# A change to a kernel

A Trainium2 kernel in raw Bass. Each change is traced through the code before it is run; then its result is given, and at the end why.

## The inputs

From the reference program:

~~~python
D_MODEL = 2048
BATCH = 1
SEQ = 256
DEPTH = 1
BLOCK = 128
N_BRANCH = 4
BRANCH_W = D_MODEL // 4
A_HEADS = 4
A_HD = BRANCH_W // (2 * A_HEADS)
B_WIDTH = BRANCH_W
B_BLOCKS = 8
B_CONV = 4
B_C = 8.0
C_HEADS = 4
C_HD = BRANCH_W // C_HEADS
D_HEADS = 8
D_KV = 2
D_GROUP = D_HEADS // D_KV
D_HD = BRANCH_W // D_HEADS
WINDOW = 128
D_FF = -(-8 * D_MODEL // (3 * 256)) * 256
IN_SIZES = (
    2 * A_HEADS * A_HD, 2 * A_HEADS * A_HD, 2 * A_HEADS * A_HD,
    B_WIDTH, B_WIDTH,
    C_HEADS * C_HD, C_HEADS * C_HD, C_HEADS * C_HD, C_HEADS,
    D_HEADS * D_HD, D_KV * D_HD, D_KV * D_HD,
    N_BRANCH * D_MODEL,
)
IN_COLS = sum(IN_SIZES)
RMS_EPS = 1e-6
NEG_INF = -1e30
HEAD_DIM = 128
N_MEM = 256
GRID_W = 64
DIL_PAIRS = ((128, 1), (512, 4), (2048, 16))
A_HEADS_PER_GROUP = 2
A_HEADS_2 = A_HEADS_PER_GROUP * len(DIL_PAIRS)
A_BLOCK = 64
B_Q_HEADS = 6
B_KV_HEADS = 2
B_QBLOCK = 128
ROPE_THETA = 10000.0
N_BRANCH_2 = 3
REL_BUCKETS = 32
REL_MAX_DIST = 1024
def setup_inputs(seed=0):
    out = dict(first_inputs(seed))
    for name, value in second_inputs(seed + 1).items():
        if name != "x":
            out[name + "_2"] = value
    return out
def setup_inputs(seed=0):
    import zlib
    import numpy as np
    out = dict(_drawn_inputs(seed))
    spreads = {}
    factors = {'b_gate': 8.0,
     'diff_lk1': 3.684,
     'diff_lq2': 3.863,
     'diff_subln': 5.655,
     'lru_ba': 8.0,
     'lru_bx': 8.0,
     'swa_sinks': 8.0,
     'norm_ffn': 3.802,
     'g_mix_2': 5.373,
     'g_qa_2': 8.0,
     'g_ka_2': 8.0,
     'g_qb_2': 8.0,
     'g_kb_2': 8.0,
     'g_mem_2': 8.0,
     'g_qc_2': 8.0,
     'g_kc_2': 8.0,
     'g_ffn_2': 8.0}
    for name, (base, spread) in spreads.items():
        noise = np.random.default_rng([zlib.crc32(name.encode()), seed]).standard_normal(out[name].shape)
        drawn = base * np.exp(spread * noise) if base else spread * noise
        out[name] = jnp.asarray(drawn.astype(out[name].dtype))
    for name, factor in factors.items():
        out[name] = (out[name] * factor).astype(out[name].dtype)
    return out
~~~

## The kernel

This version passes the check below. Parts that the changes do not touch are left out, as marked.

~~~python
import math
from contextlib import ExitStack
import numpy as np
import concourse.bass as bass
from concourse import mybir
F32 = mybir.dt.float32
F32R = mybir.dt.float32r
BF16 = mybir.dt.bfloat16
ALU = mybir.AluOpType
ACT = mybir.ActivationFunctionType
AX = mybir.AxisListType.X
P = 128
SEQ = 256
D = 2048
KT = D // P
BW = 512
NB = D // BW
D_FF = 5632
FF_PARTS = (6, 5)
CHUNK_KT = 4
HALF_KT = 2
RAW_SLOTS, PART_SLOTS = 3, 4
AHEAD = 3
# ... lines 24 to 26 left out
KB = 1024
SPANS = ((0, P), (P, 3 * P))
class Block:
    def __init__(self, label, name, b, k0, kn, cols, left, frees=1):
        self.label, self.name, self.b, self.k0, self.kn, self.cols = label, name, b, k0, kn, cols
        self.left, self.frees = left, frees
def stream_plan():
    full = lambda label, name, b, left, **kw: Block(label, name, b, 0, KT, BW, left, **kw)
    plan = [full(f"keep{b}", "w_in", b, "u") for b in range(5)]
# ... lines 36 to 42 left out
    def ffn(mark, gate, up, down, left):
        blocks, block = [], 0
# ... lines 45 to 54 left out
    for n, (y, tiles) in enumerate((("y_cross", 4), ("y_gqa", 6), ("y_dil", 2))):
# ... lines 56 to 63 left out
        self.blocks = stream_plan()
        self.at = {b.label: i for i, b in enumerate(self.blocks)}
        self.chunks, self.halves, self.last_half = [], [], []
# ... lines 67 to 81 left out
class Lanes:
    def __init__(self):
        self.movers, self.tasks, self.made, self.took = [], [], {}, []
    def step(self):
        for lane in (self.movers, self.tasks):
            while lane:
                piece = lane[0]
                if piece[2] > 0:
                    piece[2] -= 1
                    piece[3] += 1
                    break
                try:
                    piece[2] = (next(piece[1]) or 1) - 1
                    piece[3] += 1
                    break
                except StopIteration:
                    lane.remove(piece)
                    self.took.append((piece[0], piece[3]))
    def active(self, name):
        return any(piece[0] == name for lane in (self.movers, self.tasks) for piece in lane)
    def finish(self, name):
        while self.active(name):
            self.step()
    def mover(self, name, part):
        self.movers.append([name, part, 0, 0])
    def task(self, name, part):
        self.tasks.append([name, part, 0, 0])
# ... lines 109 to 113 left out
    def until(self, left, k):
        while self.made.get((left, k), 0) < parts_of(left):
            assert self.movers or self.tasks, (left, k)
            self.step()
# ... lines 118 to 150 left out
ROTATE = Steps("lo_a", "lo_b", "lo", "hi_a", "hi_b", "hi")
HEAD_RUNS = {"kc": [("kc", 0, 0, 4)], "qc": [("qc", 0, 0, 4)], "qb": [("qb", 0, 0, 4)],
             "kb": [("qb", 4, 0, 2), ("kb", 0, 2, 4)], "a0": [("qa", 0, 0, 4)],
# ... lines 154 to 159 stand in the diff
    return 2 if left == "y_dil" else 1
def turn_steps(j, left):
    return 2 if j == NB - 1 and left in ("m", "m2", "v", "v2") else 4
def walk(plan, lanes, stream, evacuate, part):
    def mover(name, *args):
        lanes.mover(name, part(name.split(":")[0], *args))
    def task(name, *args):
        lanes.task(name, part(name.split(":")[0], *args))
# ... lines 168 to 186 left out
    def residual(blocks, kind, left=None, gain=None):
# ... lines 188 to 194 left out
    def ffn(mark, left, gain):
        block = 0
        for half, n in enumerate(FF_PARTS):
            for j in range(n):
                gate, up = plan[f"{mark}gate{block + j}"], plan[f"{mark}up{block + j}"]
                stream(gate)
                if j:
                    lanes.finish(f"hidden_move:{mark}{half}{j - 1}")
                evacuate("ffn_gate", gate, mark, block + j)
                stream(up)
                evacuate("ffn_up", up, gate, mark, block + j)
                mover(f"hidden_move:{mark}{half}{j}", up, f"{mark}hidden{half}", j, block + j)
            last = half == len(FF_PARTS) - 1
# ... lines 208 to 217 stand in the diff
            stream(plan["keep_misc"])
# ... lines 219 to 226 stand in the diff
            task("lru")
        if b == 5:
            task("win")
    task("fox")
    mixing("", 4, ("lru", "diff", "win", "fox"))
    residual([f"out{j}" for j in range(NB)], "out", "v", 1)
    soon("ffn_rows:f1", "f1", at=1)
    task("memory")
# ... lines 235 to 260 left out
class Memory:
    def __init__(self, nc, ctx):
        self.nc = nc
        self.at = (nc.sbuf_base + 31) // 32 * 32
        x, raw = self.region(16 * KB), self.region(RAW_SLOTS * 8 * KB)
        hi, lo = self.region(PART_SLOTS * 4 * KB), self.region(PART_SLOTS * 4 * KB)
        u, r, q = self.region(32 * KB), self.region(48 * KB), self.region(48 * KB)
        spot = self.spot
        self.resid = spot("resid", x, 0, [2, D])
        self.raw = spot("raw", raw, 0, [RAW_SLOTS, CHUNK_KT * BW])
        self.w_hi = spot("w_hi", hi, 0, [PART_SLOTS, HALF_KT * BW], F32R)
        self.w_lo = spot("w_lo", lo, 0, [PART_SLOTS, HALF_KT * BW], F32R)
        self.ident, self.diag_mask = self.small("ident", [P]), self.small("diag_mask", [P])
        self.ones, self.junk = self.small("ones", [SEQ]), self.small("junk", [BW], BF16)
# ... lines 275 to 284 left out
        self.left = {}
        for name, base, kb, tiles in (("u", u, 0, KT), ("v", u, 0, KT), ("u2", u, 0, KT), ("v2", u, 0, KT),
                                      ("m", r, 0, KT), ("m2", r, 0, KT), ("f1hidden0", r, 0, 24),
                                      ("f1hidden1", r, 0, 24), ("f2hidden0", r, 0, 24), ("f2hidden1", r, 0, 24),
                                      ("mem", q, 8, KT), ("y_lru", q, 24, 4), ("y_diff", q, 32, 4),
                                      ("y_win", q, 40, 4), ("y_fox", r, 40, 4), ("y_cross", q, 36, 4),
                                      ("y_gqa", q, 24, 6), ("y_dil", q, 44, 2)):
# ... lines 292 to 301 left out
        self.keep = (self.lxT, self.lgT, self.aqT, self.akT, self.av, self.dqT, self.cqT, self.ckT, self.cv)
# ... lines 303 to 311 left out
        self.work, self.work2, self.xc = (spot("lru_work", q, 16, [4, SEQ]), spot("lru_work2", q, 20, [4, SEQ]),
                                          spot("xc", q, 24, [4, SEQ]))
        self.gate = [spot(f"gate{i}", q, 4 * i, [2, BW]) for i in range(2)]
        self.mixed = spot("mixed", q, 8, [2, D])
# ... lines 316 to 322 stand in the diff
        self.dest = {"qa": spot("qaT", r, 0, [6, SEQ]), "ka": spot("kaT", r, 6, [6, SEQ]),
                     "qb": spot("qbT", r, 18, [6, SEQ]), "kb": spot("kbT", r, 24, [2, SEQ]),
                     "qc": spot("qcT", r, 28, [4, SEQ]), "kc": spot("kcT", r, 32, [4, SEQ])}
# ... lines 326 to 353 left out
        self.bank = [ctx.enter_context(nc.psum_tensor(f"misc{i}", [P, BW], F32)) for i in range(4)]
# ... lines 355 to 357 left out
    def spot(self, name, base, kb, shape, dtype=F32):
        return self.nc.alloc_sbuf_tensor_at(name, [P, *shape], dtype, offset=base + int(kb * KB))
# ... lines 360 to 366 left out
    def stage_of(self, heads):
        return self.stage_m if heads == "kc" else self.stage[(HEADS.index(heads) + 1) % 2]
# ... lines 369 to 377 stand in the diff
    "x_squares", "q_scales", "keep_turned",
    "lru_dve", "lru_pe", "lru_act", "lam_landed", "diff_pe", "diff_dve", "diff_act", "diff_squares", "diff_root",
    "win_pe", "win_dve", "win_act", "fox_pe", "fox_dve", "fox_act", "sums_stored", "sums_landed",
    "bias_landed0", "bias_landed1", "gate_tanh", "mixed_added", "ffn_tanh", "ffn_scales", "v_squares", "u2_squares", "v2_squares",
    "mem_landed", "mem_squares", "gain12_done", "q_gain_done",
    "onehots_landed", "bias_rows_summed", "bias_rows_copied", "bias_rows_stored", "bias_spread",
# ... lines 384 to 390 stand in the diff
def columns_of(view, j):
    return view[:, j * BW:(j + 1) * BW]
def sync_program(e, m, s, plan, dram, out):
    def load_chunk(c):
        name, b, k, n, cols = plan.chunks[c]
        if c >= RAW_SLOTS:
            e.wait_ge(s["w_lo_done"], plan.last_half[c - RAW_SLOTS] + 1)
# ... lines 398 to 414 stand in the diff
        e.wait_ge(s["token0_done"], j + 1)
        e.dma_start(columns_of(out[0], j), columns_of(m.resid[:, 0, :], j)).then_inc(s["tokens_stored"], 16)
        e.wait_ge(s[f"acc_freed{b.slot}"], b.after)
        e.dma_start(columns_of(out[1], j), columns_of(m.resid[:, 1, :], j)).then_inc(s["tokens_stored"], 16)
    e.wait_ge(s["tokens_stored"], 16 * 2 * NB)
def pool_program(e, m, s, dram):
    scaled = [0]
    def inverse_root(o, squares, n, done):
        scaled[0] += 1
        e.tensor_scalar(o, squares, 1.0 / n, EPS, ALU.mult, ALU.add).then_inc(s["pool_scaled"], 1)
        e.wait_ge(s["pool_scaled"], scaled[0])
# ... lines 426 to 433 left out
    e.memset(m.ones[:, :], 1.0).then_inc(s["filled"], 1)
    e.memset(m.minus_half[:, :], -0.5).then_inc(s["filled"], 1)
    e.wait_ge(s["filled"], 2)
# ... lines 437 to 442 stand in the diff
                     ("table", m.table[0:32, :]),
                     ("lru_gate_w", m.gate_w[:, :, :])):
        e.dma_start(to, dram[name]).then_inc(s["consts_landed"], 16)
    e.dma_start(m.sink_rows[:, :], dram["sinks"].partition_broadcast(P)).then_inc(s["consts_landed"], 16)
    e.dma_start(m.lam_vec[:, :, :].rearrange("p a b -> p (a b)"), dram["lam_vectors"].partition_broadcast(P)).then_inc(
# ... lines 448 to 453 left out
    e.dma_start(dram["scratch_sums"], m.cfT[0:4, :]).then_inc(s["sums_stored"], 16)
    e.wait_ge(s["sums_stored"], 16)
    e.dma_start(m.sums_all[:, :, :].rearrange("p a b -> p (a b)"),
                dram["scratch_sums"].rearrange("a b -> (a b)").unsqueeze(0).partition_broadcast(P)).then_inc(
        s["sums_landed"], 16)
    row_root(1, m.row_scale["f1"][0])
    for j in range(NB):
        if j:
            e.wait_ge(s["mem_lo"], CHUNK_KT * j)
            e.wait_ge(s["mem_squares"], 2 * j)
        e.dma_start(m.memT[:, :, :], dram["memT"][:, CHUNK_KT * j:CHUNK_KT * (j + 1), :]).then_inc(s["mem_landed"], 16)
        for t in range(2):
            e.dma_start(m.mem_in[:, t, :], columns_of(dram["mem"][t], j)).then_inc(s["mem_landed"], 16)
    row_root(2, m.r_mem)
    def final_row(j):
        e.dma_start(m.final_row[j % 2][:, :],
                    dram["norm_final"][0:1, j * BW:(j + 1) * BW].partition_broadcast(P)).then_inc(
            s[f"final_row_landed{j % 2}"], 16)
    e.wait_ge(s["mem_lo"], KT)
    e.dma_start(m.onehots[0:33, :, :], dram["c_onehots"].rearrange("g p c -> p g c")).then_inc(s["onehots_landed"], 16)
    for g in range(3):
        e.wait_ge(s["bias_rows_copied"], g + 1)
        e.dma_start(dram["scratch_rows"][2 * g:2 * g + 2, :], m.bias_rows[0:2, :]).then_inc(s["bias_rows_stored"], 16)
        e.wait_ge(s["bias_rows_stored"], 16 * (g + 1))
        for h in (2 * g, 2 * g + 1):
            e.dma_start(dram["scratch_bias"][h], dram["scratch_rows"][h:h + 1, :].partition_broadcast(P)).then_inc(
# ... lines 480 to 484 left out
    e.dma_start(m.rope[:, :, :, :], dram["c_rope"]).then_inc(s["rope_landed"], 16)
    e.dma_start(m.head_gain_rows[:, :, :].rearrange("p a b -> p (a b)"),
                dram["head_gain_rows"].partition_broadcast(P)).then_inc(s["rope_landed"], 16)
# ... lines 488 to 496 left out
    for i in range(4):
        hh, qt = divmod(i, 2)
        if i >= 2:
            e.wait_ge(s["dil_pe"], DIL_PE("turn1", i - 2))
        for g in range(3):
            rows = dram["scratch_bias"][2 * g + hh]
# ... lines 503 to 505 left out
def tensor_program(e, m, s, plan):
    lanes = Lanes()
    ready, seen = {}, {}
    bank_free = [None] * 4
    turn = {"task": 0, "moved": 0}
    head_ready = {}
    def need(pair):
        sem, value = pair
        if seen.get(sem, 0) < value:
            seen[sem] = value
            e.wait_ge(s[sem], value)
    def freed(b):
        return (f"acc_freed{b.slot}", b.after)
    def task_bank():
        i = 2 + turn["task"] % 2
        turn["task"] += 1
        if bank_free[i]:
            need(bank_free[i])
        return i, m.bank[i]
    def matmul(o, w, x, start=True, stop=True):
        return e.matmul(o, w, x, start=start, stop=stop, skip_group_check=True)
    def transposes(o, tiles, done):
        need(("ident_landed", 16))
# ... lines 529 to 534 stand in the diff
        v = m.acc[b.slot]
# ... lines 536 to 547 stand in the diff
                for t in range(2):
                    o = v[:, t, 0:b.cols]
                    mm = matmul(o, tile(lhi, t), whi, first, last)
                    mm = matmul(o, tile(lhi, t), wlo, False, last)
                    mm = matmul(o, tile(llo, t), whi, False, last)
            mm.then_inc(s["half_read"], 1)
            lanes.step()
    def evacuate(kind, b, *more):
        pass
    def moved(left, j):
        yield turn_steps(j, left)
        turn["moved"] += 1
        tiles = range(4 * j, 4 * j + 4)
        lanes.wrote(left, tiles)
# ... lines 562 to 578 stand in the diff
        yield 1 + 4 + 3 + 16 + 1
        for n in range(4):
            i, bank = task_bank()
            need(("consts_landed", 16 * 10))
            need(("lru_dve", LRU_DVE("conv33")))
# ... lines 584 to 593 left out
    def paired_scores(o, q, k, done):
        for qt, (a, b) in enumerate(SPANS):
            for n in range(2):
                rows = slice(64 * n, 64 * n + 64)
                mm = matmul(o[n][:, a:b], q[rows, qt * P:(qt + 1) * P], k[rows, 0:b - a], qt == 0)
        mm.then_inc(s[done], 1)
    def banded_scores(o, q, k, done):
        for qt, (a, b) in enumerate(SPANS):
            mm = matmul(o[:, a:b], q[:, qt * P:(qt + 1) * P], k[:, 0:b - a], qt == 0)
        mm.then_inc(s[done], 1)
# ... lines 604 to 607 left out
    def diff():
# ... lines 609 to 636 left out
    def win():
        i, bank = task_bank()
# ... lines 639 to 642 left out
        for j in range(4):
# ... lines 644 to 658 left out
            for kv in range(2):
                rows = slice(64 * kv, 64 * kv + 64)
                mm = banded_av(bank[rows, :], m.dv, m.probT[kv], rows)
# ... lines 662 to 665 left out
    def fox():
        i, bank = task_bank()
# ... lines 668 to 693 left out
    def gate_tanh(b, q):
# ... lines 695 to 729 left out
        yield 12 if name in ("qb", "kb") else 7
        for kind, _, _, _ in HEAD_RUNS[name]:
            head_ready[kind] = ("heads_done", HEADS.index(name) + 1)
    def dense(name, n_heads, group, norms):
# ... lines 734 to 739 left out
        for h in range(n_heads):
# ... lines 741 to 745 left out
            for qt in range(2):
                mm = matmul(bank[:, qt * SEQ:(qt + 1) * SEQ], m.dest[kind][:, h, qt * P:(qt + 1) * P],
                            m.dest[keys][:, kv, :], qt == 0)
            mm.then_inc(s[f"{name}_pe"], 1)
# ... lines 750 to 766 left out
    def dil():
# ... lines 768 to 770 left out
        for n in range(4):
            hh, qt = divmod(n, 2)
            for g in range(3):
# ... lines 774 to 776 left out
                matmul(bank[:, 0:SEQ], m.dest["qa"][:, 2 * g + hh, qt * P:(qt + 1) * P],
                       m.dest["ka"][:, 2 * g + hh, :]).then_inc(s["dil_pe"], 1)
# ... lines 779 to 785 left out
                transposes(bank, [tile(flat, 3 * half + a) for a in range(3)], "dil_pe")
# ... lines 787 to 791 left out
            need(freed(plan["in2_4"]))
            for a in range(6):
                g, st = divmod(a, 2)
                mm = matmul(bank[:, 0:P], m.va[:, st, (2 * g + hh) * P:(2 * g + hh + 1) * P],
                            m.probdT[n % 2][:, g, st, :], a == 0, a == 5)
            mm.then_inc(s["dil_pe"], 1)
            yield
# ... lines 799 to 805 stand in the diff
    walk(plan, lanes, stream, evacuate, lambda name, *args: work[name](*args))
    return lanes.took
def scalar_program(e, m, s, plan, dram):
    lanes = Lanes()
    turn = {"moved": 0, "split": 0, "junk": None, "head_squares": 0}
    def activate(o, a, func, **kw):
        return e.activation(o, a, func, **kw)
    def scaled(o, a, scale):
        return e.activation(o, a, ACT.Copy, scale=scale)
    def square_sum(a, o, done, value):
        if turn["junk"]:
            e.wait_ge(s[turn["junk"][0]], turn["junk"][1])
# ... lines 818 to 829 stand in the diff
            e.activation(m.w_hi[:, n % PART_SLOTS, 0:HALF_KT * cols],
                         m.raw[:, c % RAW_SLOTS, o * cols:(o + HALF_KT) * cols], ACT.Copy).then_inc(s["w_hi_done"], 1)
            turn["split"] += 1
    def bias_in(b, q):
        assert not lanes.active("lru")
# ... lines 835 to 853 left out
    def evacuate(kind, b, *more):
        v = m.acc[b.slot]
        freed = s[f"acc_freed{b.slot}"]
        if kind == "keep":
            n = more[0]
            to, scale = m.keep[n], {2: m.r_q64, 5: m.r_q64, 6: m.r_q128}.get(n, m.r_mix)
            e.wait_ge(s["half_read"], b.done)
# ... lines 861 to 869 left out
            scaled(to[:, 1, :], v[:, 1, :], scale[:, 1:2]).then_inc(freed, 1)
        elif kind == "keep_misc":
            e.wait_ge(s["half_read"], b.done)
            e.wait_ge(s["filled"], 4)
# ... lines 874 to 879 left out
        elif kind == "scaled_gate":
            q = more[0]
            e.wait_ge(s["half_read"], b.done)
# ... lines 883 to 892 left out
        elif kind == "ffn_gate":
            mark, i = more
            half_r = m.row_scale[mark][1]
            e.wait_ge(s["half_read"], b.done)
            if i == 0:
                e.wait_ge(s["ffn_scales"], 2 if mark == "f1" else 4)
            e.wait_ge(s["moved_lo"], turn["moved"])
# ... lines 900 to 902 left out
        elif kind == "heads":
            name = more[0]
            row_scale = m.r_mem if name == "mem0" else m.r12
            e.wait_ge(s["half_read"], b.done)
# ... lines 907 to 914 left out
        elif kind == "values":
# ... lines 916 to 919 left out
            e.wait_ge(s["half_read"], b.done)
# ... lines 921 to 924 left out
    def moved(left, j, turned, gain=None):
        yield turn_steps(j, left)
        turn["moved"] += 1
        hi = m.left[left][0]
        e.wait_ge(s["moved_turned"], turn["moved"])
        if gain is None:
            i = activate(hi[:, 4 * j:4 * j + 4, :], turned[:, :, :], ACT.Copy)
        else:
            for k in range(4 * j, 4 * j + 4):
                i = scaled(hi[:, k, :], turned[:, k - 4 * j, :], m.gain(gain, k))
        i.then_inc(s["moved_hi"], 1)
        lanes.wrote(left, range(4 * j, 4 * j + 4))
        yield
# ... lines 938 to 967 stand in the diff
        yield 1 + 4 + 3 + 16 + 1
        for n in range(4):
# ... lines 970 to 980 left out
        activate(m.work[:, :, :], m.decay[:, :, :], ACT.Exp).then_inc(s["lru_act"], 1)
# ... lines 982 to 988 left out
        activate(m.work[:, :, :], m.work[:, :, :], ACT.Sqrt).then_inc(s["lru_act"], 1)
# ... lines 990 to 994 left out
        activate(m.left["y_lru"][0][:, :, :], m.work[:, :, :], ACT.Copy).then_inc(s["lru_act"], 1)
# ... lines 996 to 1005 left out
    def diff():
        for h in range(4):
# ... lines 1008 to 1021 left out
            scaled(m.y_tok[h % 2][:, :, :], bank[:, 0:SEQ].rearrange("p (a b) -> p a b", a=2), 1.0).then_inc(
# ... lines 1023 to 1026 left out
            scaled(m.left["y_diff"][0][:, h, :], bank[:, 0:SEQ], m.diff_cols[:, 0:1]).then_inc(s["diff_act"], 1)
            lanes.wrote("y_diff", [h])
            yield
    def win():
# ... lines 1031 to 1055 left out
    def fox():
# ... lines 1057 to 1077 left out
    def gate_tanh(b, q):
# ... lines 1079 to 1131 left out
    def heads(name, b):
# ... lines 1133 to 1138 left out
        if name == "kc":
            e.wait_ge(s["q_gain_done"], 1)
            e.wait_ge(s["consts_landed"], 16 * 10)
# ... lines 1142 to 1150 left out
    def dense(name, n_heads, group, norms):
# ... lines 1152 to 1154 left out
        for h in range(n_heads):
# ... lines 1156 to 1171 left out
            e.wait_ge(s[f"{name}_pe"], DENSE_PE("turn", h))
            scaled(pT[:, :, :], bank[:, :].rearrange("p (a b) -> p a b", a=2), 1.0).then_inc(s[f"{name}_act"], 1)
# ... lines 1174 to 1177 left out
            activate(m.left[f"y_{name}"][0][:, h, :], bank[:, 0:SEQ], ACT.Copy).then_inc(s[f"{name}_act"], 1)
            lanes.wrote(f"y_{name}", [h])
            yield
    def dil():
# ... lines 1182 to 1184 left out
        for n in range(4):
# ... lines 1186 to 1193 left out
            e.wait_ge(s["dil_dve"], DIL_DVE("max", n))
            activate(flat, flat, ACT.Exp, bias=stat[:, 0:1], accum_out=stat[:, 2:3]).then_inc(s["dil_act"], 1)
            yield 3
            for half in range(2):
                bank = task_bank()
                e.wait_ge(s["dil_pe"], DIL_PE(f"turn{half}", n))
                scaled(turned[:, 384 * half:384 * (half + 1)], bank[:, 0:384], 1.0).then_inc(s["dil_act"], 1)
            yield
            bank = task_bank()
            yield
            e.wait_ge(s["dil_pe"], DIL_PE("av", n))
# ... lines 1205 to 1217 stand in the diff
    walk(plan, lanes, stream, evacuate, lambda name, *args: work[name](*args))
    return lanes.took
def vector_program(e, m, s, plan):
    lanes = Lanes()
    turn = {"split": 0, "moved": 0, "bank": 0, "total": 0}
    def tt(o, a, b, op):
        return e.tensor_tensor(o, a, b, op)
    def ts(o, a, s1, op0, s2=None, op1=None):
        return e.tensor_scalar(o, a, s1, None, op0) if op1 is None else e.tensor_scalar(o, a, s1, s2, op0, op1)
# ... lines 1227 to 1235 stand in the diff
                s["w_lo_done"], 1)
            turn["split"] += 1
    def stream(b):
        for j in range(b.n):
            split_ahead(b.first + j)
            for i in range(HALF_KT):
                lanes.until(b.left, HALF_KT * j + i)
            lanes.step()
    def evacuate(kind, b, *more):
        v = m.acc[b.slot]
        freed = s[f"acc_freed{b.slot}"]
        if kind == "biased_gate":
# ... lines 1248 to 1250 left out
            e.wait_ge(s["half_read"], b.done)
            stt(gate[:, 1, :], v[:, 1, :], m.r_mix[:, 1:2], gate[:, 0, :], ALU.mult, ALU.add)
            stt(gate[:, 0, :], v[:, 0, :], m.r_mix[:, 0:1], gate[:, 0, :], ALU.mult, ALU.add).then_inc(freed, 1)
        elif kind == "branch":
# ... lines 1255 to 1260 left out
            else:
                e.wait_ge(s["gate_tanh"], q + 1)
            e.wait_ge(s["half_read"], b.done)
# ... lines 1264 to 1269 left out
            if n:
                e.wait_ge(freed, b.after)
                if n > 1:
                    e.wait_ge(s["mixed_added"], (12 if mark else 0) + NB * (n - 2) + c + 1)
# ... lines 1274 to 1282 stand in the diff
                    i = tt(x, v[:, t, :], x, ALU.add)
                if kind == "out_tokens" and t == 0:
                    i.then_inc(s["token0_done"], 1)
            i.then_inc(freed, 1)
        elif kind == "ffn_gate":
# ... lines 1288 to 1292 left out
        elif kind == "ffn_up":
# ... lines 1294 to 1298 left out
            e.wait_ge(s["half_read"], b.done)
            stt(sig[:, 0, :], sig[:, 0, :], half_r2[:, 0:1], v[:, 0, :], ALU.mult, ALU.mult)
            stt(sig[:, 1, :], sig[:, 1, :], half_r2[:, 1:2], v[:, 1, :], ALU.mult, ALU.mult).then_inc(freed, 1)
    def turn_squares(tokens, turned, steps, done):
        squares = tokens.rearrange("p t (m n b) -> p t m n b", m=4, n=4)
        to = turned[:, :, :].rearrange("p m (t i b) -> p t m i b", t=2, i=4)
        for n in range(16):
            i, f = divmod(n, 4)
            mm = e.transpose(to[32 * f:32 * f + 32, :, :, i, :], squares[32 * i:32 * i + 32, :, :, f, :])
            if n == 15:
                mm.then_inc(s[done], 1)
            if (n + 1) % (16 // steps) == 0:
                yield
    def moved(left, j, tokens, turned, gain=None):
        yield from turn_squares(tokens, turned, turn_steps(j, left), "moved_turned")
        turn["moved"] += 1
        hi, lo = m.left[left]
        e.wait_ge(s["moved_hi"], turn["moved"])
        if gain is None:
            tiles = slice(4 * j, 4 * j + 4)
# ... lines 1319 to 1329 left out
    def row_total(squares, done, value):
        e.wait_ge(s[done], value)
        tt_total = e.tensor_reduce(m.totals[turn["total"]], squares.rearrange("p (t j) -> p t j", j=NB), AX, ALU.add)
        tt_total.then_inc(s["row_total"], 1)
        turn["total"] += 1
    def take_low(left, source, gain, k, hi_done, lo_done):
        hi, lo = m.left[left]
        e.wait_ge(s[hi_done], k + 1)
# ... lines 1338 to 1354 stand in the diff
        e.wait_ge(s["lam_landed"], 16)
        for i in range(2):
            tt(m.lam_vec[:, 2 * i, :], m.lam_vec[:, 2 * i, :], m.lam_vec[:, 2 * i + 1, :], ALU.mult).then_inc(done, 1)
            e.wait_ge(done, at(f"prod{i}"))
            e.tensor_reduce(lam[:, i:i + 1], m.lam_vec[:, 2 * i, :], AX, ALU.add).then_inc(done, 1)
        yield
        e.wait_ge(s["diff_act"], DIFF_ACT("lam"))
        tt(lam[:, 2:3], lam[:, 1:2], lam[:, 0:1], ALU.subtract).then_inc(done, 1)
        e.wait_ge(done, at("lam_diff"))
        ts(m.lam_col, lam[:, 2:3], -LAM_INIT, ALU.add).then_inc(done, 1)
        e.wait_ge(s["consts_landed"], 16 * 10)
# ... lines 1366 to 1371 stand in the diff
        steps = [n]
        def after(i):
# ... lines 1374 to 1396 left out
    def lru():
        done, at = s["lru_dve"], LRU_DVE
        e.wait_ge(s["consts_landed"], 16 * 10)
# ... lines 1400 to 1403 left out
        tt(m.soft_e, m.lru_cols[:, 7, :], m.neg, ALU.min).then_inc(done, 1)
# ... lines 1405 to 1409 left out
        tt(m.soft, m.soft, m.neg, ALU.add).then_inc(done, 1)
# ... lines 1411 to 1435 left out
        stt(m.work[:, :, :], m.work[:, :, :], 1.0, m.work2[:, :, :], ALU.add, ALU.mult).then_inc(done, 1)
        yield 3
        e.wait_ge(s["lru_act"], LRU_ACT("tanh"))
        ts(m.decay[:, :, :], m.work[:, :, :], 1.0, ALU.add).then_inc(done, 1)
        yield 2
        e.wait_ge(done, at("decay"))
        tt(m.work[:, :, :], m.decay[:, :, :], m.decay[:, :, :], ALU.mult).then_inc(done, 1)
        yield 2
        e.wait_ge(done, at("decay2"))
        stt(m.work[:, :, :], m.work[:, :, :], 1.0, m.work2[:, :, :], ALU.add, ALU.mult).then_inc(done, 1)
        yield 2
        e.wait_ge(done, at("loss"))
        ts(m.work[:, :, :], m.work[:, :, :], -1.0, ALU.mult, 2.0 ** -100, ALU.max).then_inc(done, 1)
# ... lines 1449 to 1478 left out
        hi, lo = m.left["y_lru"]
# ... lines 1480 to 1486 left out
    def diff():
        done, at = s["diff_dve"], DIFF_DVE
        gain = m.diff_cols
        for h in range(4):
# ... lines 1491 to 1529 left out
            hi, lo = m.left["y_diff"]
# ... lines 1531 to 1535 left out
    def win():
        done, at = s["win_dve"], WIN_DVE
        ts(m.neg_sink, m.sink_rows[:, :], -1.0, ALU.mult).then_inc(done, 1)
        bank = task_bank()
# ... lines 1540 to 1542 left out
        for j in range(4):
# ... lines 1544 to 1571 left out
            hi, lo = m.left["y_win"]
# ... lines 1573 to 1576 left out
    def fox():
        done, at = s["fox_dve"], FOX_DVE
        rows = slice(0, 36)
        f, exp_f, v, v2 = (m.fox_work[rows, i, :] for i in range(4))
        log, neg = m.fox_log[rows, 0, :], m.fox_log[rows, 1, :]
        bank = task_bank()
# ... lines 1583 to 1608 left out
        for h in range(4):
# ... lines 1610 to 1627 left out
            hi, lo = m.left["y_fox"]
# ... lines 1629 to 1632 left out
    def gate_tanh(b, q):
# ... lines 1634 to 1647 left out
        left, first = ("v", 0) if mark == "f1" else ("v2", 2)
# ... lines 1649 to 1693 left out
    def heads(name, b):
# ... lines 1695 to 1706 left out
        def rotate(t):
# ... lines 1708 to 1712 left out
            x0, x1, work = pairs[:, :, :, 0], pairs[:, :, :, 1], m.rope_work[:, :, :]
# ... lines 1714 to 1721 left out
            tt(work, x1, cos, ALU.mult).then_inc(done, 1)
            e.wait_ge(done, at("hi_b", k))
            tt(outs[:, :, :, 1], outs[:, :, :, 1], work, ALU.add).then_inc(done, 1)
# ... lines 1725 to 1728 left out
        if rotary:
# ... lines 1730 to 1735 left out
            e.wait_ge(s["rotate"], ROTATE("hi", n - 3))
# ... lines 1737 to 1743 left out
    def dense(name, n_heads, group, norms):
# ... lines 1745 to 1747 left out
        done = s[f"{name}_dve"]
        for h in range(n_heads):
# ... lines 1750 to 1762 left out
            hi, lo = m.left[f"y_{name}"]
            e.wait_ge(s[f"{name}_act"], DENSE_ACT("y_hi", h))
            tt(lo[:, h, :], bank[:, 0:SEQ], hi[:, h, :].bitcast(F32), ALU.subtract).then_inc(done, 1)
            lanes.wrote(f"y_{name}", [h])
            yield
    def dil():
# ... lines 1769 to 1771 left out
        done, at = s["dil_dve"], DIL_DVE
        for n in range(4):
# ... lines 1774 to 1777 left out
            for g in range(3):
                bank = task_bank()
                e.wait_ge(s["dil_pe"], DIL_PE(f"scores{g}", n))
                tt(p[:, g, :], bank[:, 0:SEQ], p[:, g, :], ALU.add).then_inc(done, 1)
# ... lines 1782 to 1785 left out
            e.wait_ge(s["dil_act"], DIL_ACT("exp", n))
# ... lines 1787 to 1795 left out
            hi, lo = m.left["y_dil"]
            o = slice(qt * P, (qt + 1) * P)
            e.wait_ge(s["dil_act"], DIL_ACT("y_hi", n))
# ... lines 1799 to 1805 stand in the diff
    walk(plan, lanes, stream, evacuate, lambda name, *args: work[name](*args))
    return lanes.took
def build(nc, dram, out):
    plan = Stream()
# ... lines 1810 to 1830 left out
def blocks(w, width=BW):
# ... lines 1832 to 1834 left out
def column(v):
    return np.ascontiguousarray(v.reshape(-1, P).T)
def constants():
    pos = np.arange(P, dtype=np.float32)
    diff = pos[:, None] - pos[None, :]
# ... lines 1840 to 1868 left out
def lay_out(i):
# ... lines 1870 to 1879 left out
    for k, n in enumerate(order):
        wb = i["w_branch"][0, n]
        a[f"w_branch{k}"] = blocks(wb[pair] if n == 3 else wb)
    a["w_out"] = blocks(i["w_out"][0])
    a["w_ffn_gate"], a["w_ffn_up"] = blocks(i["w_ffn_gate"][0]), blocks(i["w_ffn_up"][0])
    a["w_ffn_down"] = blocks(i["w_ffn_down"][0])
    a["x"] = i["x"].reshape(2, P, D)
# ... lines 1887 to 1892 stand in the diff
    a["lru_cols"] = np.stack([column(i["lru_conv_w"][0, j]) for j in range(4)] +
                             [column(i[n][0]) for n in ("lru_conv_b", "lru_ba", "lru_bx", "lru_lambda")], 1)
    diag = np.zeros((2, 4, P, P), np.float32)
    for g, n in enumerate(("lru_wa", "lru_wx")):
# ... lines 1897 to 1922 left out
def kernel(**inputs):
# ... lines 1924 to 1927 left out
    dram = {n: nc.dram_tensor(f"in_{n}", v.shape, mybir.dt.from_np(v.dtype), kind="ExternalInput").ap()
            for n, v in arrays.items()}
    dram["scratch_bias"] = nc.dram_tensor("scratch_bias", (6, P, BW), F32, kind="Internal").ap()
    dram["scratch_rows"] = nc.dram_tensor("scratch_rows", (6, BW), F32, kind="Internal").ap()
    dram["scratch_sums"] = nc.dram_tensor("scratch_sums", (4, SEQ), F32, kind="Internal").ap()
# ... lines 1933 to 1936 left out
~~~

## The check

Each version is built for the chip and then run in the instruction-level simulator with its race detector on. The run must end, and the outputs must be finite and agree with the reference within bounds. A version can fail by a data race, a semaphore race, a deadlock, NaN or inf, wrong values, a read of memory that it has not written, or a refusal by the build. The simulator fills memory that was never written with NaN and refuses most reads of bytes that still belong to an earlier tile. The race detector takes semaphore waits and drains, with what follows from them, as order. Queue order serves between TensorE's matmuls and transposes, except in the row-tile case below; on another engine it does not order a compute instruction's write after an earlier compute instruction's read, whatever the distance. It also counts as data races, when nothing orders them, two engines on one PSUM bank and 32-partition quadrant, reads included; two matmuls from different row tiles of one tiling mode into one bank and quadrant; and two Pool instructions in which different Q7 cores both read or both write the same 16 partitions, the cores being counted from each operand's start partition. A wait on an engine's compute instruction covers its earlier compute instructions. Most reads of SBUF or PSUM bytes last written under another tensor's name are refused, padding included.

## Change 1, to the kernel above

~~~diff
--- before.py
+++ after.py
@@ -154,6 +154,8 @@
              "a1": [("qa", 4, 0, 2), ("ka", 0, 2, 4)], "a2": [("ka", 2, 0, 4)]}
 HEADS = tuple(HEAD_RUNS)
 KEEP_TURNED = (0, 1, 2, 3, 5, 6, 7)
+WARM_UP = 4
+X_TILES = ((0,), (1,), *((k, k + 1) for k in range(2, KT, 2)))
 BLOCK_HEADS = {"mem0": "kc", "in2_0": "qc", "in2_1": "qb", "in2_2": "kb", "in2_5": "a0", "in2_6": "a1",
                "in2_7": "a2"}
 def parts_of(left):
@@ -208,10 +210,9 @@
             downs = [f"{mark}down{half}{j}" for j in range(NB)]
             residual(downs, "out_tokens" if last and mark == "f2" else "down", left if last else None, gain)
             block += n
-    for j in range(NB):
-        mover(f"x_move:{j}", j)
+    for n, tiles in enumerate(X_TILES):
+        mover(f"x_move:{n}", tiles)
     task("rows")
-    task("lam")
     lanes.step()
     for b in range(9):
         if b == 5:
@@ -219,8 +220,12 @@
             evacuate("keep_misc", plan["keep_misc"])
             task("diff")
         stream(plan[f"keep{b}"])
-        lanes.finish("rows")
-        evacuate("keep", plan[f"keep{b}"], b)
+        if b == 0:
+            task("first_out", plan["keep0"])
+            task("lam")
+        else:
+            lanes.finish("first_out")
+            evacuate("keep", plan[f"keep{b}"], b)
         if b in KEEP_TURNED:
             mover(f"keep_turn:{b}", plan[f"keep{b}"], b)
         if b == 0:
@@ -316,7 +321,9 @@
         self.silu = [spot(f"silu{i}", q, 4 * i, [2, BW]) for i in range(2)]
         self.spare = [spot(f"spare{i}", q, 4 * i, [4, SEQ]) for i in range(2)]
         self.mixed_turned = spot("mixed_turned", q, 24, [4, SEQ])
-        self.xT, self.memT = spot("xT", r, 0, [KT, SEQ]), spot("memT", q, 40, [CHUNK_KT, SEQ])
+        x_all = spot("xT", r, 0, [KT + KT * SEQ])
+        self.x_first, self.xT = x_all[:, 0:KT + 2 * SEQ], x_all[:, KT:].rearrange("p (k s) -> p k s", k=KT)
+        self.memT = spot("memT", q, 40, [CHUNK_KT, SEQ])
         self.mem_in = spot("mem_in", q, 44, [2, BW])
         self.onehots, self.bias_rows = spot("onehots", q, 40, [3, BW]), spot("bias_rows", q, 46, [BW])
         self.final_row = [spot(f"final_row{i}", q, 40 + 2 * i, [BW]) for i in range(2)]
@@ -369,9 +376,12 @@
     def turned_of(self, heads):
         return self.heads_turned[0 if heads == "kc" else 1]
     def gain(self, which, k):
+        if which == "mix":
+            return self.x_first[:, k:k + 1]
         return self.gain12[:, k:k + 1] if which == "12" else self.gains[:, which, k:k + 1]
 SEMAPHORES = (
-    "ident_landed", "gains_landed", "first_landed", *(f"xT_landed{j}" for j in range(NB)), "consts_landed", "filled", "act_warm",
+    "ident_landed", "gains_landed", "first_landed0", "first_landed1", "first_hi", "first_lo", "x_first_landed",
+    *(f"xT_landed{j}" for j in range(NB)), "consts_landed", "filled", "act_warm",
     *(f"x_landed{t}{j}" for t in range(2) for j in range(NB)), *(f"raw_landed{i}" for i in range(RAW_SLOTS)),
     "w_hi_done", "w_lo_done", "half_read", "acc_freed0", "acc_freed1",
     "u_hi", "u_lo", "mem_hi", "mem_lo", "heads_squared", "heads_done", "moved_turned", "moved_hi", "moved_lo", "row_total", "row_root", "pool_scaled",
@@ -384,7 +394,7 @@
     "final_row_landed0", "final_row_landed1", "normed", "norm_squares", "rope_landed",
     "head_squares", "head_root", "head_scaled", "rotate",
     "cross_pe", "cross_dve", "cross_act", "gqa_pe", "gqa_dve", "gqa_act",
-    "skew_landed0", "skew_landed1", "dil_pe", "dil_dve", "dil_act", "token0_done", "tokens_stored",
+    "skew_landed0", "skew_landed1", "dil_pe", "dil_dve", "dil_act", "token0_done", "token0_read", "tokens_stored",
 )
 def tile(view, j):
     return view[:, j * P:(j + 1) * P]
@@ -398,17 +408,17 @@
         e.dma_start(m.raw[:, c % RAW_SLOTS, 0:n * cols], dram[name][b, :, k * cols:(k + n) * cols]).then_inc(
             s[f"raw_landed{c % RAW_SLOTS}"], 16)
     half = HALF_KT * BW
-    e.dma_start(m.raw[:, 0, 0:half], dram["w_in"][0, :, 0:half]).then_inc(s["first_landed"], 16)
+    for i in range(HALF_KT):
+        e.dma_start(columns_of(m.raw[:, 0, :], i), columns_of(dram["w_in"][0], i)).then_inc(s[f"first_landed{i}"], 16)
     e.dma_start(m.raw[:, 0, half:2 * half], dram["w_in"][0, :, half:2 * half]).then_inc(s["raw_landed0"], 16)
     for j in range(1, NB):
         tiles = slice(CHUNK_KT * j, CHUNK_KT * (j + 1))
         e.dma_start(m.xT[:, tiles, :], dram["xT"][:, tiles, :]).then_inc(s[f"xT_landed{j}"], 16)
-        if j < RAW_SLOTS:
-            load_chunk(j)
+        load_chunk(j)
     for j in range(NB):
         for t in range(2):
             e.dma_start(columns_of(m.resid[:, t, :], j), columns_of(dram["x"][t], j)).then_inc(s[f"x_landed{t}{j}"], 16)
-    for c in range(RAW_SLOTS, len(plan.chunks)):
+    for c in range(NB, len(plan.chunks)):
         load_chunk(c)
     for j in range(NB):
         b = plan[f"f2down1{j}"]
@@ -437,6 +447,8 @@
     e.memset(m.table[32:33, :], 1.0).then_inc(s["filled"], 1)
     e.wait_ge(s["filled"], 3)
     e.memset(m.cf_tok[:, :, :], 0.0).then_inc(s["filled"], 1)
+    e.wait_ge(s[f"x_landed1{NB - 1}"], 16)
+    e.dma_start(m.ident[:, :], dram["c_ident"]).then_inc(s["ident_landed"], 16)
     for name, to in (("c_diag_mask", m.diag_mask[:, :]), ("c_dist_a", m.dist_a[:, :]), ("c_dist_d", m.dist_d[:, :]),
                      ("lru_cols", m.lru_cols[:, :, :]), ("subln_col", m.subln_col[:, :]),
                      ("head_gain_cols", m.head_gain_cols[:, :]), ("fox_bias", m.fox_bias[0:36, :]),
@@ -529,6 +541,19 @@
         for i, a in enumerate(tiles):
             t = e.transpose(o[:, i * P:(i + 1) * P], a, m.ident[:, :])
         t.then_inc(s[done], 1)
+    def last_half(b, v, hi, lo):
+        left_hi, left_lo = m.left[b.left]
+        for t in range(2):
+            for i in range(HALF_KT):
+                kt = b.kn - HALF_KT + i
+                need(ready[b.left, kt])
+                whi, wlo = hi[:, i * b.cols:(i + 1) * b.cols], lo[:, i * b.cols:(i + 1) * b.cols]
+                o, last = v[:, t, 0:b.cols], i == HALF_KT - 1
+                matmul(o, tile(left_hi[:, kt, :], t), whi, False, last)
+                matmul(o, tile(left_hi[:, kt, :], t), wlo, False, last)
+                mm = matmul(o, tile(left_lo[:, kt, :], t), whi, False, last)
+            mm.then_inc(s["half_read" if t else "token0_read"], 1)
+        lanes.step()
     def stream(b):
         if b.before:
             need((f"acc_freed{b.slot}", b.before))
@@ -536,12 +561,18 @@
         left_hi, left_lo = m.left[b.left]
         for j in range(b.n):
             h = b.first + j
-            e.wait_ge(s["w_lo_done"], h + 1)
+            if h:
+                e.wait_ge(s["w_lo_done"], h + 1)
             hi, lo = m.w_hi[:, h % PART_SLOTS, :], m.w_lo[:, h % PART_SLOTS, :]
+            if h == len(plan.halves) - 1:
+                last_half(b, v, hi, lo)
+                continue
             for i in range(HALF_KT):
                 kt = HALF_KT * j + i
                 first, last = kt == 0, kt == b.kn - 1
                 lanes.until(b.left, kt)
+                if h == 0:
+                    need(("w_lo_done" if i else "first_lo", 1))
                 need(ready[b.left, kt])
                 whi, wlo = hi[:, i * b.cols:(i + 1) * b.cols], lo[:, i * b.cols:(i + 1) * b.cols]
                 lhi, llo = left_hi[:, kt, :], left_lo[:, kt, :]
@@ -562,17 +593,19 @@
         for k in tiles:
             ready[left, k] = ("moved_lo", turn["moved"])
         yield
-    def x_move(j):
-        for k in range(CHUNK_KT * j, CHUNK_KT * (j + 1)):
+    def x_move(tiles):
+        for k in tiles:
             ready["u", k] = ("u_lo", k + 1)
             lanes.wrote("u", [k])
         yield
     def rows():
-        yield 7
+        yield 10
+    def first_out(b):
+        yield
     def lam():
         yield 2
     def keep_turn(block, b):
-        yield 8
+        yield 8 if b else 9
     def turned(b):
         return ("keep_turned", KEEP_TURNED.index(b) + 1)
     def lru():
@@ -799,7 +832,10 @@
             bank_free[i] = ready["y_dil", hh] = ("dil_dve", DIL_DVE("y_lo", n))
             lanes.wrote("y_dil", [hh])
             yield
-    work = {"x_move": x_move, "rows": rows, "lam": lam, "keep_turn": keep_turn, "lru": lru, "diff": diff, "win": win, "fox": fox, "gate_tanh": gate_tanh,
+    e.wait_ge(s["filled"], 1)
+    for _ in range(WARM_UP):
+        matmul(m.bank[0][:, 0:SEQ], m.ones[:, 0:P], m.ones[:, :])
+    work = {"x_move": x_move, "rows": rows, "first_out": first_out, "lam": lam, "keep_turn": keep_turn, "lru": lru, "diff": diff, "win": win, "fox": fox, "gate_tanh": gate_tanh,
             "mixed_move": mixed_move, "row_squares": row_squares, "resid_move": resid_move, "ffn_rows": ffn_rows,
             "hidden_move": hidden_move, "memory": memory, "final_rows": final_rows, "table": table, "norm": norm,
             "heads": heads, "dense": dense, "dil": dil}
@@ -818,12 +854,18 @@
         e.activation(m.junk[:, 0:a.shape[1]], a, ACT.Square, accum_out=o).then_inc(s[done], 1)
         turn["junk"] = (done, value)
     def split_ahead(h):
-        while turn["split"] < min(h + min(AHEAD, h + 1) + 1, len(plan.halves)):
+        while turn["split"] < min(h + min(AHEAD, h // 2) + 1, len(plan.halves)):
             n = turn["split"]
             c, o, cols = plan.halves[n]
             if n == 0:
-                e.wait_ge(s["first_landed"], 16)
-            elif o == 0 or n == 1:
+                for i in range(HALF_KT):
+                    lanes.until("u", i)
+                    e.wait_ge(s[f"first_landed{i}"], 16)
+                    e.activation(columns_of(m.w_hi[:, 0, :], i), columns_of(m.raw[:, 0, :], i), ACT.Copy).then_inc(
+                        s["w_hi_done" if i else "first_hi"], 1)
+                turn["split"] = 1
+                continue
+            if o == 0 or n == 1:
                 e.wait_ge(s[f"raw_landed{c % RAW_SLOTS}"], 16 * (c // RAW_SLOTS + 1))
             if n >= PART_SLOTS:
                 e.wait_ge(s["half_read"], n - PART_SLOTS + 1)
@@ -938,30 +980,37 @@
     def task_bank():
         turn["bank"] = turn.get("bank", -1) + 1
         return m.bank[2 + turn["bank"] % 2]
-    def x_move(j):
-        if j == 0:
+    def x_move(tiles):
+        if tiles[0] == 0:
+            e.wait_ge(s["x_first_landed"], 16)
+        elif tiles[0] == 2:
+            e.wait_ge(s["xT_landed0"], 16)
             e.wait_ge(s["gains_landed"], 16)
-        e.wait_ge(s[f"xT_landed{j}"], 16)
-        for k in range(CHUNK_KT * j, CHUNK_KT * (j + 1)):
-            scaled(m.left["u"][0][:, k, :], m.xT[:, k, :], m.gain(0, k)).then_inc(s["u_hi"], 1)
+        elif tiles[0] % CHUNK_KT == 0:
+            e.wait_ge(s[f"xT_landed{tiles[0] // CHUNK_KT}"], 16)
+        for k in tiles:
+            scaled(m.left["u"][0][:, k, :], m.xT[:, k, :], m.gain("mix", k)).then_inc(s["u_hi"], 1)
             lanes.wrote("u", [k])
         yield
     def rows():
-        yield
+        yield 5
         for j in range(NB):
-            yield
             for t in range(2):
                 e.wait_ge(s[f"x_landed{t}{j}"], 16)
                 square_sum(columns_of(m.resid[:, t, :], j), m.squares_x[:, NB * t + j:NB * t + j + 1],
                            "x_squares", 2 * j + t + 1)
-        yield 2
+            yield
+        yield
+    def first_out(b):
+        evacuate("keep", b, 0)
+        yield
     def lam():
         yield
         e.wait_ge(s["diff_dve"], DIFF_DVE("sum1"))
         activate(m.attn[3][:, 0:2], m.attn[3][:, 0:2], ACT.Exp).then_inc(s["diff_act"], 1)
         yield
     def keep_turn(block, b):
-        yield 8
+        yield 8 if b else 9
     def lru():
         e.wait_ge(s["lru_dve"], LRU_DVE("e"))
         activate(m.soft_e, m.soft_e, ACT.Exp).then_inc(s["lru_act"], 1)
@@ -1205,13 +1254,13 @@
             activate(m.left["y_dil"][0][:, hh, qt * P:(qt + 1) * P], bank[:, 0:P], ACT.Copy).then_inc(s["dil_act"], 1)
             lanes.wrote("y_dil", [hh])
             yield
+    e.dma_start(m.x_first, dram["x_first"]).then_inc(s["x_first_landed"], 16)
+    e.dma_start(m.xT[:, 2:CHUNK_KT, :], dram["xT"][:, 2:CHUNK_KT, :]).then_inc(s["xT_landed0"], 16)
     e.dma_start(m.gains[:, :, :], dram["gains"]).then_inc(s["gains_landed"], 16)
-    e.dma_start(m.xT[:, 0:CHUNK_KT, :], dram["xT"][:, 0:CHUNK_KT, :]).then_inc(s["xT_landed0"], 16)
-    e.dma_start(m.ident[:, :], dram["c_ident"]).then_inc(s["ident_landed"], 16)
     e.wait_ge(s["filled"], 2)
     scaled(m.junk[:, 0:16], m.minus_half[:, :], 1.0).then_inc(s["act_warm"], 1)
     turn["junk"] = ("act_warm", 1)
-    work = {"x_move": x_move, "rows": rows, "lam": lam, "keep_turn": keep_turn, "lru": lru, "diff": diff, "win": win, "fox": fox, "gate_tanh": gate_tanh,
+    work = {"x_move": x_move, "rows": rows, "first_out": first_out, "lam": lam, "keep_turn": keep_turn, "lru": lru, "diff": diff, "win": win, "fox": fox, "gate_tanh": gate_tanh,
             "mixed_move": mixed_move, "row_squares": row_squares, "resid_move": resid_move, "ffn_rows": ffn_rows,
             "hidden_move": hidden_move, "memory": memory, "final_rows": final_rows, "table": table, "norm": norm,
             "heads": heads, "dense": dense, "dil": dil}
@@ -1227,9 +1276,18 @@
     def stt(o, a, c, b, op0, op1):
         return e.scalar_tensor_tensor(o, a, c, b, op0, op1)
     def split_ahead(h):
-        while turn["split"] < min(h + min(AHEAD, h + 1) + 1, len(plan.halves)):
+        while turn["split"] < min(h + min(AHEAD, h // 2) + 1, len(plan.halves)):
             n = turn["split"]
             c, o, cols = plan.halves[n]
+            if n == 0:
+                for i in range(HALF_KT):
+                    lanes.until("u", i)
+                    e.wait_ge(s["w_hi_done" if i else "first_hi"], 1)
+                    tt(columns_of(m.w_lo[:, 0, :], i), columns_of(m.raw[:, 0, :], i),
+                       columns_of(m.w_hi[:, 0, :], i).bitcast(F32), ALU.subtract).then_inc(
+                        s["w_lo_done" if i else "first_lo"], 1)
+                turn["split"] = 1
+                continue
             hi, lo = m.w_hi[:, n % PART_SLOTS, 0:HALF_KT * cols], m.w_lo[:, n % PART_SLOTS, 0:HALF_KT * cols]
             e.wait_ge(s["w_hi_done"], n + 1)
             tt(lo, m.raw[:, c % RAW_SLOTS, o * cols:(o + HALF_KT) * cols], hi.bitcast(F32), ALU.subtract).then_inc(
@@ -1274,9 +1332,14 @@
                 tt(m.mixed[:, :, cs], m.mixed[:, :, cs], gate[:, :, :], ALU.add).then_inc(s["mixed_added"], 1)
         elif kind in ("out", "down", "out_tokens"):
             j = more[0]
-            e.wait_ge(s["half_read"], b.done)
+            if b is plan.blocks[-1]:
+                e.wait_ge(s["token0_read"], 1)
+            else:
+                e.wait_ge(s["half_read"], b.done)
             for t in range(2):
                 x = columns_of(m.resid[:, t, :], j)
+                if t and b is plan.blocks[-1]:
+                    e.wait_ge(s["half_read"], b.done)
                 if kind == "out":
                     i = stt(x, v[:, t, :], 0.5, x, ALU.mult, ALU.add)
                 else:
@@ -1338,17 +1401,19 @@
         stt(lo[:, k, :], source, m.gain(gain, k), hi[:, k, :].bitcast(F32), ALU.mult, ALU.subtract).then_inc(
             s[lo_done], 1)
         lanes.wrote(left, [k])
-    def x_move(j):
-        for k in range(CHUNK_KT * j, CHUNK_KT * (j + 1)):
-            take_low("u", m.xT[:, k, :], 0, k, "u_hi", "u_lo")
+    def x_move(tiles):
+        for k in tiles:
+            take_low("u", m.xT[:, k, :], "mix", k, "u_hi", "u_lo")
         yield
     def rows():
-        yield 6
+        yield 9
         row_total(m.squares_x, "x_squares", 8)
         yield
         e.wait_ge(s["row_root"], 1)
         ts(m.r_q64, m.r_mix, 64 ** -0.5, ALU.mult)
         ts(m.r_q128, m.r_mix, 128 ** -0.5, ALU.mult).then_inc(s["q_scales"], 1)
+    def first_out(b):
+        yield
     def lam():
         done, at = s["diff_dve"], DIFF_DVE
         lam, gain = m.attn[3], m.diff_cols
@@ -1366,6 +1431,8 @@
         ts(gain[:, 0:1], m.subln_col[:, :], 1.0 - LAM_INIT, ALU.mult).then_inc(done, 1)
         yield
     def keep_turn(block, b):
+        if b == 0:
+            yield
         e.wait_ge(s[f"acc_freed{block.slot}"], block.after)
         yield from turn_squares(m.keep_tok[KEEP_TURNED.index(b) % 2][:, :, :], m.keep[b], 8, "keep_turned")
     def log1p(o, a, v, v2, done, n):
@@ -1799,7 +1866,7 @@
             tt(lo[:, hh, o], bank[:, 0:P], hi[:, hh, o].bitcast(F32), ALU.subtract).then_inc(done, 1)
             lanes.wrote("y_dil", [hh])
             yield
-    work = {"x_move": x_move, "rows": rows, "lam": lam, "keep_turn": keep_turn, "lru": lru, "diff": diff, "win": win, "fox": fox, "gate_tanh": gate_tanh,
+    work = {"x_move": x_move, "rows": rows, "first_out": first_out, "lam": lam, "keep_turn": keep_turn, "lru": lru, "diff": diff, "win": win, "fox": fox, "gate_tanh": gate_tanh,
             "mixed_move": mixed_move, "row_squares": row_squares, "resid_move": resid_move, "ffn_rows": ffn_rows,
             "hidden_move": hidden_move, "memory": memory, "final_rows": final_rows, "table": table, "norm": norm,
             "heads": heads, "dense": dense, "dil": dil}
@@ -1887,6 +1954,7 @@
     a["mem"] = i["mem_2"].reshape(2, P, D)
     for to, of in (("xT", i["x"]), ("memT", i["mem_2"])):
         a[to] = of.reshape(SEQ, KT, P).transpose(2, 1, 0)
+    a["x_first"] = np.concatenate([column(i["norm_mix"].reshape(-1)), a["xT"][:, 0:2, :].reshape(P, 2 * SEQ)], 1)
     a["gains"] = np.stack([column(i[n].reshape(-1)) for n in
                            ("norm_mix", "norm_ffn", "norm_final", "g_mix_2", "g_ffn_2", "g_mem_2")], 1)
     a["norm_final"] = i["norm_final"].reshape(1, D)
~~~

### Trace

1. Hunks in order.
- Constants: `WARM_UP = 4`; `X_TILES` = (0,), (1,), (2,3) … (14,15), nine movers.
- `walk`: nine `x_move` movers; `lam` moves behind a new task `first_out`; block 0 is evacuated by that task.
- `Memory`: `xT` becomes a view of `x_all`, with `x_first` over its head.
- `gain("mix")` reads `x_first`.
- Semaphores: `first_landed0/1`, `first_hi`, `first_lo`, `x_first_landed`, `token0_read`.
- Sync: two first DMAs; chunks 1 to 3 load inside the `xT` loop.
- Pool: the `ident` DMA, behind `x_landed13`.
- TensorE: `last_half`, new waits for h = 0, new yields, warm-up matmuls into `m.bank[0]`.
- ScalarE and VectorE: `split_ahead` with `h // 2` and a split half 0; `x_move`, `rows`, `first_out`, `keep_turn`; new DMAs; VectorE waits on `token0_read` for the last block.
- Host: `a["x_first"]`.

2. Does `x_all` fit and match? It is 16 + 4096 fp32 = 16448 bytes, 64 more than before, inside the 48 KiB region `r`. Bytes 16384 to 16448 of `r` are new; the tensors of lines 292 to 311 are left out. `x_first` is 16 + 512 = 528 columns, and the host array is 16 + 512. Tiles 0, 1 come from `x_first`, 2:4 from `xT_landed0`, 4 to 15 from Sync. All of `x_all` is written under one name.

3. `x_move` waits on ScalarE: tile 0 `x_first_landed`, tile 2 `xT_landed0` and `gains_landed`, tiles 4, 8, 12 `xT_landed1..3`; tiles 1, 6, 10, 14 follow an earlier wait on the same sequencer. VectorE's `take_low` waits `u_hi >= k + 1`, which carries those waits. The counts stay 1 to 16.

4. Half 0. ScalarE writes column i behind `first_landed{i}`, increments `first_hi` then `w_hi_done`. VectorE waits on each and increments `first_lo` then `w_lo_done`. TensorE needs `first_lo` at i = 0 and `w_lo_done >= 1` at i = 1. Half 0 still counts once on each `*_done`, so `n + 1` holds for later halves. The ScalarE wait for half 1 is kept by `n == 1`.

5. Can Sync deadlock at `load_chunk(3)`? It waits `w_lo_done >= last_half[0] + 1` = 2. It comes after the `xT_landed3` DMA and before the `x_landed` DMAs. Split limit `h + min(3, h // 2) + 1`: h = 0 gives 1, h = 1 gives 2, h = 2 gives 4, h = 4 gives 7, h = 6 gives 10. Step count on VectorE: the first `lanes.step()` moves tile 0; the split at h = 0 takes two steps (one removes mover 0, since `remove` then loops to mover 1, so in fact one step); one more step closes j = 0. Half 1 is then split near step 3. ScalarE's `rows` yields 5 and first waits on `x_landed` at step 6; VectorE's yields 9. ScalarE's `stream` is left out; with the VectorE shape, half 1 is issued before step 6 and Sync is released. The slot 0 overwrite by chunk 3 is covered by `w_lo_done >= 2`, which also covers VectorE's column 0 read and, through `w_hi_done`, ScalarE's.

6. `rows` lengths: TensorE 10; ScalarE 5 + 4 + 1 = 10; VectorE 9 + 1 = 10. `keep_turn` for b = 0: 9, 9, 1 + 8. Tasks run in order, so `first_out` follows `rows`, and `lanes.finish("first_out")` at b = 1 drains both. VectorE's `keep_turn:0` waits `acc_freed` of block 0; ScalarE's `first_out` needs `half_read`, row scales from VectorE's `rows`. Steps through block 0: 1, 2, 3, then one per j for seven more gives step 10, with `until` already met. Step 11: the mover takes its empty `yield`, the tasks end `rows` (the `q_scales` writes) and run `first_out`. Step 12: VectorE waits `acc_freed`, after `row_total` and `q_scales` were issued. The added `yield` puts that wait behind the `q_scales` writes.

7. Warm-up. `filled >= 1` is met first by the `ones` memset; the second memset's increment is from the same engine. Whether a `filled >= 1` wait existed earlier is not printed. Increments come in Pool issue order and the check lets a wait on an engine's instruction count by position. Output is 256 fp32, one bank, `start=True`. `task_bank` gives only `m.bank[2]` and `m.bank[3]`, so no task writes or reads `bank[0]` later. Earlier engine writes to `bank[0]` are not printed.

8. `ident` on Pool: `row_root` comes later in the Pool queue and needs `x_squares` = 8, which needs all `x_landed` anyway. `transposes` needs `ident_landed`. No new cycle arises.

9. `last_half`. The order becomes t outer, i inner. `start` is False throughout, right since kn > 2. `m.acc` holds `[2, BW]` fp32: t = 0 is 2 KiB, one bank, t = 1 the next bank, given `v[:, t, 0:512]` is a legal matmul output. The Trainium skill, PSUM — Partial Sum Buffer, makes the conflict unit bank × quadrant, so VectorE reading t = 0 while TensorE writes t = 1 is clean. `token0_read` fires on the last t = 0 matmul; `half_read` once at t = 1, so `b.done` is unchanged. VectorE waits `half_read` before t = 1.

10. What did the removed wait also cover for t = 0? The VectorE write to `resid[:, 0, j = 3]`: earlier readers were ordered through TensorE's progress, and `token0_read` covers all earlier matmuls and the same waits. `ready[b.left, kt]`: `last_half` omits `lanes.until`, but these hidden tiles were consumed by three earlier down blocks, so the keys exist. `w_lo_done >= h + 1` precedes it. The stop flag: t = 0, i = 1 issues three matmuls with `last`, as in the main loop. The sync wait `token0_done >= j + 1` is unchanged.

11. The neighbour of `first_out`: block 1 uses the other slot if slots alternate; block 2 waits `acc_freed` by `b.before`. At b = 1, `finish("first_out")` precedes `evacuate`, so the `freed` order holds. `task("lru")` for b == 0's branch sits behind `lam`; the condition line for it is cut. `lam` writes `attn[3]` and counts on `diff_dve` before `diff`, same task lane, order kept.

12. Late read of `x_first`: gains are read only in `x_move`, finished by `u_lo` = 16. Kept tensors in `r` that overwrite `xT` are written after `half_read` of a block needing `u_lo` = 16. A tensor at `r` + 16 KiB written at start would collide with the new 64 bytes; those lines are left out. `w_hi` slot reuse keeps `half_read >= n - 3`; with lookahead 3, at h = 6 n = 9 needs 6 halves read, which need only earlier splits and tiles up to 11.

13. Weighing. No printed line gives a fault. The riskiest new access is VectorE's early read of `v[:, 0, :]` in the last block, closed by `e.wait_ge(s["token0_read"], 1)` and the separate bank. Residual risk lies in the 64 extra bytes, the `filled >= 1` wait and ScalarE's unseen `stream`. The forecast is a pass.

Verdict before the run: it passes the check (chance of passing: 72 in 100).

### Result

The version passed the check.

## Why change 1 passed

A near version read memory that it had not written, or went out of bounds:

~~~text
RuntimeError: Attempt to read data for sbuf tensor xT_148 (id: 105) accessed memory that's potentially conflicting with
  - x_first_147 (line 365, 
~~~

From that version to this one:

~~~diff
--- before.py
+++ after.py
@@ -322,6 +322,7 @@
         self.spare = [spot(f"spare{i}", q, 4 * i, [4, SEQ]) for i in range(2)]
         self.mixed_turned = spot("mixed_turned", q, 24, [4, SEQ])
-        self.x_first = spot("x_first", r, 0, [KT + 2 * SEQ])
-        self.xT, self.memT = spot("xT", r, 4 * KT / KB, [KT, SEQ]), spot("memT", q, 40, [CHUNK_KT, SEQ])
+        x_all = spot("xT", r, 0, [KT + KT * SEQ])
+        self.x_first, self.xT = x_all[:, 0:KT + 2 * SEQ], x_all[:, KT:].rearrange("p (k s) -> p k s", k=KT)
+        self.memT = spot("memT", q, 40, [CHUNK_KT, SEQ])
         self.mem_in = spot("mem_in", q, 44, [2, BW])
         self.onehots, self.bias_rows = spot("onehots", q, 40, [3, BW]), spot("bias_rows", q, 46, [BW])
@@ -1254,5 +1255,5 @@
             lanes.wrote("y_dil", [hh])
             yield
-    e.dma_start(m.x_first[:, :], dram["x_first"]).then_inc(s["x_first_landed"], 16)
+    e.dma_start(m.x_first, dram["x_first"]).then_inc(s["x_first_landed"], 16)
     e.dma_start(m.xT[:, 2:CHUNK_KT, :], dram["xT"][:, 2:CHUNK_KT, :]).then_inc(s["xT_landed0"], 16)
     e.dma_start(m.gains[:, :, :], dram["gains"]).then_inc(s["gains_landed"], 16)
~~~

The riskiest place is the new DMA `e.dma_start(m.x_first, dram["x_first"])`. It carries 16 gain columns plus tiles 0 and 1 of `xT`: 528 fp32, bytes 0 to 2112 of region `r`. `x_move` then reads those tiles as `m.xT[:, k, :]`, and no other DMA writes them, since the next one starts at `2:CHUNK_KT`.

The deciding rule comes from the check and the message: most reads of SBUF or PSUM bytes last written under another tensor's name are refused. The line `x_all = spot("xT", r, 0, [KT + KT * SEQ])` satisfies it. `x_first` and `xT` are both views of one tensor, so writer and reader share the name.

The near version allocated two tensors, `x_first` at byte 0 and `xT` at byte 64 (`4 * KT / KB`). They overlap on bytes 64 to 2112. Its message reports a read of `xT_148` conflicting with `x_first_147`. The reader is not named; it is likely ScalarE's `scaled(...)` of tile 0, behind `x_first_landed`. Both versions address the same bytes behind the same wait, so that fault is likely one of naming only; not run on a chip.

The other tight place is `load_chunk(3)`, which now precedes the `x_landed` DMAs. VectorE splits half 1 after step 3, and `yield 5` delays ScalarE's first `x_landed` wait to step 6.

The trace in hindsight. The forecast was right. Step 2 decided it: "All of `x_all` is written under one name". Step 13 ranked another access as riskiest.

Step 5: "takes two steps" is false; it takes one, as the step itself corrects. Step 6: "row scales from VectorE's `rows`" is inexact; block 0 takes `m.r_mix`, which VectorE's `rows` only reads after `row_root`. Step 11: "the condition line for it is cut" is false; `if b == 0:` is printed as that hunk's last context line.

Steps 5 (`last_half[0]`, ScalarE's `stream`), 8 (first `row_root` call), 9 (`m.acc` shape, `kn`), 11 (slots) and 12 (kept tensors) rested on left-out lines. Step 7 guessed how `filled >= 1` is judged.

The pass settles, for the simulator only, the 64 extra bytes, the `filled >= 1` wait and the `load_chunk(3)` cycle.

To carry over. When a change merges two loads into one DMA whose destination covers bytes that are later read through another SBUF name, check that the destination and the reader are views of a single allocation, not two allocations at overlapping offsets.
